# A change to a kernel

A Trainium2 kernel in raw Bass. Each change is traced through the code before it is run; then its result is given, and at the end why.

## The inputs

From the reference program:

~~~python
D_MODEL = 1024
BATCH = 1
SEQ = 256
DEPTH = 2
GRID_W = 64
CTX_LEN = 256
HEAD_DIM = 64
ROPE_THETA = 10000.0
NORM_EPS = 1e-6
Q_BLOCK = 128
NEG_INF = -1e30
ADA_CHUNKS = 6
NA_HEADS = 8
NA_WIN_H = 8
NA_WIN_W = 16
DIFF_HEADS = 4
DIFF_V_DIM = 2 * HEAD_DIM
GQA_Q_HEADS = 8
GQA_KV_HEADS = 2
GQA_GROUP = GQA_Q_HEADS // GQA_KV_HEADS
MLA_HEADS = 8
MLA_NOPE = 64
MLA_ROPE = 32
MLA_QK = MLA_NOPE + MLA_ROPE
MLA_V = 64
MLA_Q_RANK = 256
MLA_KV_RANK = 128
D_FF = 2816
N_EXPERTS = 8
TOP_K = 2
D_FF_EXPERT = 3584
MOE_BLOCK = 128
N_EVEN = (DEPTH + 1) // 2
N_ODD = DEPTH // 2
EVEN_COLS = (NA_HEADS * HEAD_DIM, NA_HEADS * HEAD_DIM, NA_HEADS * HEAD_DIM,
             DIFF_HEADS * 2 * HEAD_DIM, DIFF_HEADS * 2 * HEAD_DIM, DIFF_HEADS * DIFF_V_DIM)
ODD_COLS = (GQA_Q_HEADS * HEAD_DIM, GQA_KV_HEADS * HEAD_DIM, GQA_KV_HEADS * HEAD_DIM,
            MLA_Q_RANK, MLA_KV_RANK, MLA_ROPE)
EVEN_IN = sum(EVEN_COLS)
ODD_IN = sum(ODD_COLS)
~~~

The reference program's inputs, by name, type and shape:

~~~text
x: float32 [1, 256, 1024]
c: float32 [1, 1024]
ctx: float32 [1, 256, 1024]
c_ctx: float32 [1024]
ada_w: float32 [2, 1024, 6144]
ada_b: float32 [2, 6144]
norm1_g: float32 [2, 1024]
norm2_g: float32 [2, 1024]
ev_w_in: float32 [1, 1024, 3072]
ev_w_out: float32 [1, 1024, 1024]
na_q_g: float32 [1, 64]
na_k_g: float32 [1, 64]
na_rpb: float32 [1, 8, 15, 31]
diff_q_g: float32 [1, 64]
diff_k_g: float32 [1, 64]
diff_lq1: float32 [1, 64]
diff_lk1: float32 [1, 64]
diff_lq2: float32 [1, 64]
diff_lk2: float32 [1, 64]
diff_subln_g: float32 [1, 128]
ffn_w_gate: float32 [1, 1024, 2816]
ffn_w_up: float32 [1, 1024, 2816]
ffn_w_down: float32 [1, 2816, 1024]
od_w_in: float32 [1, 1024, 1184]
od_w_out: float32 [1, 1024, 1024]
gqa_q_g: float32 [1, 64]
gqa_k_g: float32 [1, 64]
mla_cq_g: float32 [1, 256]
mla_w_uq: float32 [1, 256, 768]
mla_ckv_g: float32 [1, 128]
mla_w_ukv: float32 [1, 128, 1024]
mla_q_g: float32 [1, 96]
mla_k_g: float32 [1, 96]
moe_router: float32 [1, 1024, 8]
moe_w1: float32 [1, 8, 1024, 3584]
moe_w3: float32 [1, 8, 1024, 3584]
moe_w2: float32 [1, 8, 3584, 1024]
~~~

## The kernel

This version passes the check below. Parts that the changes do not touch are left out, as marked.

~~~python
import math
from contextlib import ExitStack
import numpy as np
import concourse.bass as bass
from concourse import mybir
F32 = mybir.dt.float32
F32R = mybir.dt.float32r
I32 = mybir.dt.int32
ALU = mybir.AluOpType
ACT = mybir.ActivationFunctionType
AX = mybir.AxisListType
P = 128
D = 1024
KT = D // P
S_LAT = 256
S_ALL = 512
# ... lines 17 to 27 left out
NE = 8
# ... lines 29 to 55 left out
VEC_N = _o
# ... lines 57 to 96 left out
    def after(self, ins):
        ins.then_inc(self.sem, 1)
        self.n += 1
        self.eng.wait_ge(self.sem, self.n if self.reg is None else self.reg * self.per + self.n)
def build_kernel(nc, a, out):
    with ExitStack() as ctx:
        def sb(name, shape, dt=F32):
            return ctx.enter_context(nc.sbuf_tensor(name, shape, dt))
        def sem(name):
            return ctx.enter_context(nc.semaphore(name))
        xT = sb("xT", [P, KT, S_ALL])
        cst = sb("cst", [P, CST_N])
        vec = sb("vec", [P, VEC_N])
# ... lines 110 to 113 left out
        ng = sb("ng", [P, 2, 2, KT])
        ada = sb("ada", [P, 2, 48, 2])
        amod = sb("amod", [P, 2, 2, KT, 2])
# ... lines 117 to 128 left out
        rtr = sb("rtr", [P, KT, NE])
# ... lines 130 to 133 left out
        with ExitStack() as scope:
            bt = scope.enter_context(nc.sbuf_tensor("bt", [P, 8, 6, GRID_W], F32))
# ... lines 136 to 138 left out
        with ExitStack() as early:
# ... lines 140 to 142 left out
            scr = early.enter_context(nc.sbuf_tensor("scr", [P, 11, 512], F32))
        with ExitStack() as scope:
            ring3r = scope.enter_context(nc.sbuf_tensor("ring3_high", [P, SLOT], F32R))
            scope.enter_context(nc.sbuf_tensor("heads_kept", [P, 12288], F32))
            h0l = scope.enter_context(nc.sbuf_tensor("h0l", [P, KT, S_ALL], F32R))
            scope.enter_context(nc.sbuf_tensor("h0h_kept", [P, KT, S_ALL], F32))
            scope.enter_context(nc.sbuf_tensor("squares_kept", [P, 2, 512], F32))
            scr_hi = scope.enter_context(nc.sbuf_tensor("scr_high", [P, FU], F32R))
        with ExitStack() as dense:
            dense.enter_context(nc.sbuf_tensor("ring3_kept", [P, SLOT], F32))
# ... lines 153 to 155 left out
            hTh = dense.enter_context(nc.sbuf_tensor("hTh", [P, KT, S_ALL], F32R))
            dense.enter_context(nc.sbuf_tensor("scr_kept", [P, 6, 512], F32))
            fsb = dense.enter_context(nc.sbuf_tensor("fsb", [P, FU], F32R))
        assert 16384 == (KT + 2 * HALF_T[0]) * S_ALL
        with ExitStack() as scope:
            scope.enter_context(nc.sbuf_tensor("below_values", [P, SLOT + 8192], F32))
# ... lines 162 to 178 left out
        ps = [ctx.enter_context(nc.psum_tensor(f"ps{b}", [P, 512], F32)) for b in range(8)]
# ... lines 180 to 202 left out
        h0raw = area(8192, KT, S_ALL)
# ... lines 204 to 229 left out
        rt, rstd = scr[:, 4, :], scr[:, 5, :]
# ... lines 231 to 255 left out
        at = {nj: g for g, nj in enumerate(order)}
# ... lines 257 to 270 left out
        s_vec = sem("gains_and_router_loaded")
# ... lines 272 to 277 left out
        ada_tr = sem("modulation_rows_turned")
        ada_rd = sem("modulation_turns_taken")
        w_hi = sem("projection_weights_high_ready")
        w_lo = sem("projection_weights_low_ready")
        n00_low = sem("n00_low_parts_ready")
# ... lines 283 to 292 left out
        gain_rd = sem("gains_prepared")
        lam_in = sem("lambda_dots_ready")
        lam_ex = sem("lambda_exps_ready")
        norm = {}
        for nm in ("n00", "n01", "n10"):
            norm[nm] = {k: sem(f"{nm}_{k}") for k in ("square", "summed", "root", "scaled", "ready")}
# ... lines 299 to 303 left out
        for nm in ("L0", "L1"):
            proj[nm] = {k: sem(f"proj{nm}_{k}") for k in
# ... lines 306 to 308 left out
        for nm in ("A0", "A1"):
            att[nm] = {k: sem(f"att{nm}_{k}") for k in
# ... lines 311 to 313 left out
        for nm in ("O0", "O1"):
            outp[nm] = {k: sem(f"out{nm}_{k}") for k in ("done", "added")}
# ... lines 316 to 425 left out
        def piece(g, i):
            return rslot(g)[:, i * FU:(i + 1) * FU]
        def piece_hi(c, i):
            if c % 2 == 1:
                return ring3r[:, i * FU:(i + 1) * FU]
            return fsa[:, i, :] if i < 3 else scr_hi[:, :]
        def piece_lo(c, i):
            return ring012r[:, slot_of(at["W0", c]), i * FU:(i + 1) * FU]
# ... lines 434 to 470 left out
        for v, (c, t, hh) in enumerate(sequence):
            b = v % 4
            tb = tn[v % 3]
            ts = slice(t * P, (t + 1) * P)
# ... lines 475 to 541 left out
        for us in units.values():
# ... lines 543 to 551 left out
        def att_plan(layer):
            diffs, heads = [], []
            tiles = range(4) if layer == 0 else range(2)
            for t in tiles:
# ... lines 556 to 558 left out
                for p in range(4):
                    qs = slice(t * P, (t + 1) * P)
                    lo, hi = slice(0, 64), slice(64, 128)
                    if layer == 0:
# ... lines 563 to 566 left out
                        heads.append(dict(kind="head", t=t, nk=nk, col=p * P, last=(p == 3), half=0,
                                          q=[QT0[0][r, p, qs] for r in (lo, hi)],
                                          k=[QT0[1][r, p, k0:512] for r in (lo, hi)],
                                          bias=[bt[:, 2 * p + e, 2 - 2 * t:6 - 2 * t, :] if t < 2 else None
# ... lines 571 to 573 left out
                    else:
                        kv = p // 2
                        diffs.append(dict(kind="head", t=t, nk=nk, col=p * P, last=(p == 3), half=0,
                                          q=[QcT[r, p, qs] for r in (lo, hi)], k=[KcT[r, kv, :] for r in (lo, hi)],
                                          bias=[None, None],
# ... lines 579 to 619 left out
        def _(sp):
# ... lines 621 to 627 left out
            sp.dma_start(xT[:, :, 0:S_LAT], a["xT"].rearrange("(k p) n -> p k n", p=P)).then_inc(s_x, 16)
            sp.dma_start(xT[:, :, S_LAT:S_ALL], a["ctxT"].rearrange("(k p) n -> p k n", p=P)).then_inc(s_x, 16)
# ... lines 630 to 633 left out
            for g, (nm, j) in enumerate(order):
                if nm == "F0" and 2 <= j <= 4:
                    n0, n1 = ((0, 6), (6, 12), (12, NI))[j - 2]
                    sp.wait_ge(z_set, 1)
                    for z in range(2):
                        sp.dma_start(xs_rows[:, n0:n1, 512 * z:512 * z + 512],
                                     zeros.unsqueeze(1).to_broadcast([P, n1 - n0, 512])).then_inc(s_zero, 16)
                if (nm, j) == ("F0", 5):
                    for z in range(2):
                        sp.dma_start(ys[(NE - 1) * CAP:, :].rearrange("(n p) d -> p n d", p=P)[:, :, 512 * z:512 * z + 512],
                                     zeros.unsqueeze(1).to_broadcast([P, NE + 1, 512])).then_inc(s_zero, 16)
# ... lines 645 to 649 left out
                elif nm == "F0":
                    if j == 0:
                        sp.wait_ge(outp["O0"]["done"], 4)
                    load(g, slot3(g, 256)[:, 0:KT, :], cols(a["ffn_w_gate"], 256 * j, 256))
                    load(g, slot3(g, 256)[:, KT:2 * KT, :], cols(a["ffn_w_up"], 256 * j, 256), wait=False)
                elif nm == "D0":
                    r0 = (j // 4) * HALF_T[0] * P
                    rows = slice(r0, r0 + HALF_T[j // 4] * P)
# ... lines 658 to 701 left out
            for i in range(4):
                sp.wait_ge(m_add, 4 + i + 1)
                sp.dma_start(outk[:, 2 * i:2 * i + 2, :], xT[:, 2 * i:2 * i + 2, 0:S_LAT]).then_inc(s_out, 16)
            sp.wait_ge(s_out, 64)
        @block.gpsimd
        def _(pool):
            ch = Chain(pool, p_step)
            pool.memset(scond[:, :, :], 0.0).then_inc(s_czero, 1)
            pool.memset(ones[:, :], 1.0).then_inc(s_ones, 1)
            pool.wait_ge(gain_rd, 1)
            def rotate(nm):
                s = proj[nm]
                for un in units[nm]:
                    if not un["groups"]:
                        continue
                    if un.get("c") == "kv":
                        continue
                    pool.wait_ge(s["taken"], un["x"] + 1)
                    for gr in un["groups"]:
                        nh, hd = gr["nh"], gr["hd"]
                        gb = gr["gain"].unsqueeze(1).to_broadcast([P, nh, hd])
# ... lines 723 to 733 left out
                        pool.tensor_tensor(va, x, cos.unsqueeze(1).to_broadcast([P, nh, rl]), ALU.mult)
# ... lines 735 to 737 left out
                        for c in range(2):
                            for ax in range(2):
                                ins = pool.tensor_tensor(b4[:, :, ax, c, :], x4[:, :, ax, 1 - c, :],
                                                         s4[:, ax, c, :].unsqueeze(1).to_broadcast([P, nh, q]), ALU.mult)
# ... lines 742 to 762 left out
                        pool.wait_ge(s["rotary_ready"], rotary_of[t])
            def att_pool(nm):
                s, pl = att[nm], plans[nm]
                for jb in pl["pairs"]:
                    i = jb["pair"]
                    pool.wait_ge(s["inverse"], i + 1)
                    for e in range(2 if jb["kind"] == "head" else 1):
# ... lines 770 to 775 stand in the diff
            for rr in range(2):
                for h in range(8):
                    off = (h * RPB_DR + 1 - rr) * RPB_ROW + GRID_W - 1
                    pool.dma_start(bt[rr * 64:rr * 64 + 64, h, :, :],
                                   bass.AP(rp.tensor, off, [[2 * GRID_W - 2, 64], [RPB_ROW, 6], [1, 64]])).then_inc(s_bt, 16)
            att_pool("A0")
            pool.wait_ge(att["A0"]["turned"], plans["A0"]["banks"])
            pool.memset(zeros, 0.0).then_inc(z_set, 1)
            for f in range(FT):
# ... lines 785 to 787 left out
                pool.tensor_tensor(hidl[:, kept(f), :], hbuf[f % 2], hidh[:, kept(f), :].bitcast(F32), ALU.subtract)\
# ... lines 789 to 819 left out
        def _(act):
            ch = Chain(act, a_step)
            act.dma_start(adab[:, :, :].rearrange("p a b -> p (a b)"), a["adab"]).then_inc(s_cst, 16)
            act.dma_start(ng[:, :, :, :].rearrange("p a b c -> p (a b c)"), a["ng"]).then_inc(s_cst, 16)
# ... lines 824 to 827 left out
            def root(nm, nt, summed=1):
                s = norm[nm]
# ... lines 830 to 832 left out
            def proj_act(nm, between=lambda x: None):
                s = proj[nm]
                def squares(un):
                    v = un["v"]
                    act.wait_ge(s["done"], un["x"] + 1)
# ... lines 838 to 843 left out
                def root(un):
# ... lines 845 to 851 left out
                    for gr in un["groups"]:
                        ins = act.activation(rt8[:, v % 4, o:o + gr["nh"]], ss[:, v % 4, o:o + gr["nh"]], ACT.Sqrt,
                                             bias=eps[:, 0:1], scale=1.0 / gr["hd"])
# ... lines 855 to 867 left out
                us = units[nm]
                for x in range(len(us) + (3 if nm == "L0" else 1)):
# ... lines 870 to 877 left out
                    if late and nm == "L0":
                        store(us[x - 3])
                    between(x)
                return store
            def att_act(nm, between=lambda i: None):
                s, pl = att[nm], plans[nm]
                for i in range(NSTEP[nm]):
                    if nm == "A0" and i == ROOT_STEP:
                        act.wait_ge(s["ored"], 4)
                        act.activation(rt8[:, 0:2, :], ss[:, 0:2, :], ACT.Sqrt, bias=eps[:, 0:1], scale=1.0 / P)\
                           .then_inc(s["oroot"], 1)
                    jb = job_at(pl, i - LAG_TURN)
                    if jb is not None:
                        for e in range(2 if jb["kind"] == "head" else 1):
                            act.wait_ge(s["turned"], jb["banks0"] + e + 1)
                            if jb["kind"] == "sub":
                                act.activation(hTh[:, 4:8, jb["t"] * P:(jb["t"] + 1) * P],
                                               ps[4][:, :].rearrange("p (a b) -> p a b", b=P), ACT.Copy)\
# ... lines 896 to 900 left out
                            act.activation(probT[2 * (n % 2) + e][:, 0:jb["nk"]], ps[4 + e][:, 0:jb["nk"]], ACT.Copy)\
                               .then_inc(s["copied"], 1)
                    jb = job_at(pl, i)
                    if is_pair(jb):
                        n = jb["pair"]
                        for e in range(2):
# ... lines 907 to 910 left out
                            act.activation(prob[2 * (n % 3) + e][:, 0:jb["nk"]],
                                           ps[jb["sbank"] + e][:, 0:jb["nk"]], ACT.Exp, bias=nmx[:, c:c + 1], scale=1.0,
# ... lines 913 to 915 left out
                    if jb is not None and jb["last"]:
# ... lines 917 to 919 left out
                        if jb["kind"] == "diff":
                            act.activation(O0[:, t, 512:1024], bank[:, :], ACT.Copy)
# ... lines 922 to 924 left out
                        else:
                            act.activation((hTh if nm == "A0" else hT)[:, 4 * jb["half"]:4 * jb["half"] + 4, t * P:(t + 1) * P],
                                           bank[:, :].rearrange("p (a b) -> p a b", b=P), ACT.Copy).then_inc(s["out"], 1)
            act.wait_ge(s_x, 32)
            for k in range(KT):
                if k >= 4:
                    act.wait_ge(norm["n00"]["summed"], k - 3)
# ... lines 932 to 950 stand in the diff
                    act.wait_ge(slot_full[slot_of(g)], 16 * loads_upto(g))
# ... lines 952 to 961 stand in the diff
            def between(x):
                c = x // 4
                if x % 4 == 3 and c < 6:
                    act.wait_ge(ada_used, RING + c + 1)
                    act.wait_ge(ada_tr, RING + c)
                    act.activation(adar0, ps[6][:, :], ACT.Copy).then_inc(ada_row, 1)
                if x % 4 in (1, 2) and c < 5:
                    for i in (2 * (x % 4) - 2, 2 * (x % 4) - 1):
                        weights_hi(c + 1, i)
            proj_act("L0", between)
            def output_hi(h, i):
                if i == 0:
                    g = at["O0", h]
                    act.wait_ge(slot_full[slot_of(g)], 16 * loads_upto(g))
                act.activation(o_piece_hi(h, i), o_piece(h, i), ACT.Copy).then_inc(o_hi, 1)
# ... lines 977 to 982 left out
            def unit_high(u):
# ... lines 984 to 988 left out
                act.activation(unit_parts(u)[0], w, ACT.Copy).then_inc(f_hi, 1)
            for d in range(KT):
# ... lines 991 to 997 left out
                for c in range(2):
                    tc = slice(c * S_LAT, (c + 1) * S_LAT)
                    ins = act.activation(xa0[:, d, tc], xT[:, d, tc], ACT.Copy, scale=amod[:, 0, 1, d, c:c + 1])
                ins.then_inc(n_xa, 1)
            act.wait_ge(norm["n01"]["summed"], 1)
            act.activation(rt8[:, 0, 0:4], ps[6][:, 0:4], ACT.Sqrt, bias=eps[:, 0:1], scale=1.0 / D)\
               .then_inc(norm["n01"]["root"], 1)
            for k in range(KT):
                act.wait_ge(norm["n01"]["scaled"], k + 1)
                for c in range(2):
                    tc = slice(c * S_LAT, (c + 1) * S_LAT)
                    act.activation(hTh[:, k, tc], hraw[:, k, tc], ACT.Identity, bias=ada[:, 0, 24 + k, c:c + 1])\
                       .then_inc(norm["n01"]["ready"], 1)
            unit_high(4)
            for u in range(UF, NUF + UF + 1):
                if 5 <= u < NUF:
                    unit_high(u)
                if u - UF in up_at:
                    f = up_at[u - UF]
                    act.wait_ge(mul_rd, 2 + f + 1)
                    act.activation(hidh[:, kept(f), :], hbuf[f % 2], ACT.Copy).then_inc(f_hh, 1)
# ... lines 1019 to 1034 left out
            act.wait_ge(norm["n10"]["summed"], 1)
            act.activation(rt8[:, 0, 0:4], ps[6][:, 0:4], ACT.Sqrt, bias=eps[:, 0:1], scale=1.0 / D)\
               .then_inc(norm["n10"]["root"], 1)
            for c in range(2):
                for k in range(KT):
                    act.wait_ge(norm["n10"]["scaled"], KT * c + k + 1)
                    hv = hT[:, k, c * S_LAT:(c + 1) * S_LAT]
                    act.activation(hv, hv, ACT.Identity, bias=ada[:, 1, k, c:c + 1]).then_inc(norm["n10"]["ready"], 1)
            def between(x):
# ... lines 1044 to 1047 left out
                if i == 0:
                    act.activation(ro[:, 7, 1, :], ps[6][:, 0:NE], ACT.Copy).then_inc(sb_rd, 1)
                else:
                    act.activation(shift_b[:, (i - 1) * 512:i * 512], ps[8 - i][:, :], ACT.Copy).then_inc(sb_rd, 1)
# ... lines 1052 to 1056 left out
            def unit_hi(u, base):
# ... lines 1058 to 1061 left out
                act.activation(whi[:, u % URING, :], mslot[(u // 4) % MRING][:, (u % 4) * UNIT:(u % 4 + 1) * UNIT],
                               ACT.Copy).then_inc(m_hi, 1)
            for d in range(KT):
                act.wait_ge(outp["O1"]["added"], d + 1)
                act.activation(xa[:, d, :], xT[:, d, 0:S_LAT], ACT.Copy, scale=amod[:, 1, 1, d, 0:1]).then_inc(xa_rd, 1)
                if d == 3:
                    act.wait_ge(outp["O1"]["done"], 4)
# ... lines 1069 to 1084 left out
            def item_act(n, last):
                for h in range(NU):
# ... lines 1087 to 1097 left out
                    if last and h in (73, 74, 75, 76):
# ... lines 1099 to 1101 left out
                        act.activation(pick[c][t], pick[c][t], ACT.Copy, scale=R(1)[:, c, t:t + 1]).then_inc(c_scaled, 1)
# ... lines 1103 to 1108 left out
                act.activation(ytok[:, 0:512], ps[0][:, :], ACT.Copy).then_inc(m_ya, 1)
                if last:
                    act.wait_ge(m_pe, last_n * NU + NU)
                    act.activation(ytok[:, 512:1024], ps[1][:, :], ACT.Copy).then_inc(m_yb, 1)
# ... lines 1113 to 1119 left out
        def _(dve):
# ... lines 1121 to 1131 left out
            adam = ada[:, :, :, :].rearrange("p l m c -> p (l m) c")
            adabm = adab[:, :, :].rearrange("p l m -> p (l m)")
# ... lines 1134 to 1151 left out
            def acc_take(n):
# ... lines 1153 to 1155 left out
                dve.tensor_tensor(adam[:, ms, 0:nq], ps[6 + n % 2][:, 0:8].rearrange("p (m c) -> p m c", c=2)[:, :, 0:nq],
                                  adabm[:, ms].unsqueeze(2).to_broadcast([P, 4, nq]), ALU.add).then_inc(take_rd, 1)
            def ada_take(c):
                dve.wait_ge(ada_tr, RING + c + 1)
                ms = slice(16 + 4 * c, 20 + 4 * c)
                dve.tensor_tensor(adam[:, ms, :], ps[7][:, 0:8].rearrange("p (m c) -> p m c", c=2),
                                  adabm[:, ms].unsqueeze(2).to_broadcast([P, 4, 2]), ALU.add).then_inc(take_rd, 1)
            def mod(l, w, nc_=2):
                ch.after(dve.scalar_tensor_tensor(out=amod[:, l, w, :, 0:nc_], in0=ada[:, l, 24 * w + 8:24 * w + 16, 0:nc_],
                                                  scalar=1.0, in1=ng[:, w, l, :].unsqueeze(2).to_broadcast([P, KT, nc_]),
                                                  op0=ALU.add, op1=ALU.mult))
            def norm_recip(nm, nt):
                dve.wait_ge(norm[nm]["root"], 1)
                ch.after(dve.reciprocal(rstd[:, 0:nt], rt[:, 0:nt]))
            def proj_dve(nm, between=lambda x: None):
                s, us = proj[nm], units[nm]
                def take(x, un):
                    if un["copies"]:
                        if un["groups"]:
                            dve.wait_ge(s["squared"], un["v"] + 1)
                        else:
                            dve.wait_ge(s["done"], x + 1)
# ... lines 1178 to 1199 left out
                def second(un):
# ... lines 1201 to 1206 left out
                    if un.get("c") == "kv":
# ... lines 1208 to 1212 left out
                        dve.tensor_tensor(gr["dst"][:, :, MLA_NOPE:MLA_QK],
                                          krt[:, un["t"], :].unsqueeze(1).to_broadcast([P, 4, MLA_ROPE]),
                                          by_head.to_broadcast([P, 4, MLA_ROPE]), ALU.mult).then_inc(s["keys_scaled"], 1)
# ... lines 1216 to 1246 left out
            def att_dve(nm):
                s, pl = att[nm], plans[nm]
                for i in range(NSTEP[nm] + 1):
# ... lines 1250 to 1258 left out
                                ch.after(dve.tensor_tensor(b3, b3, jb["bias"][e], ALU.add))
# ... lines 1260 to 1262 left out
                    if jb is not None and jb["kind"] == "diff":
# ... lines 1264 to 1266 left out
                        dve.wait_ge(s["scaled"], jb["scales"])
# ... lines 1268 to 1279 left out
                    elif jb is not None:
# ... lines 1281 to 1283 left out
                        ch.after(dve.tensor_tensor(o3, o3, r4.unsqueeze(2).to_broadcast([P, 4, P]), ALU.mult))
                        dve.tensor_tensor(o3, o3, vv("diff_subln_g").unsqueeze(1).to_broadcast([P, 4, P]),
# ... lines 1286 to 1295 left out
                    if jb is not None and jb["kind"] == "sub":
                        ts = slice(jb["t"] * P, (jb["t"] + 1) * P)
                        dve.wait_ge(s["copied"], jb["banks"])
                        dve.tensor_tensor(outl[:, 4:8, ts], v3(ps[4][:, :], P), hTh[:, 4:8, ts].bitcast(F32), ALU.subtract)\
                           .then_inc(sub_lo, 1)
                    jb = job_at(pl, i - LAG_PV - 1)
                    if nm == "A0" and jb is not None and jb["last"] and jb["kind"] == "head":
                        ts = slice(jb["t"] * P, (jb["t"] + 1) * P)
                        dve.wait_ge(s["out"], jb["t"] + 1)
                        dve.tensor_tensor(outl[:, 0:4, ts], v3(ps[6 + jb["group"] % 2][:, :], P),
                                          hTh[:, 0:4, ts].bitcast(F32), ALU.subtract).then_inc(out_lo, 1)
# ... lines 1307 to 1310 left out
            def out_dve(nm, l, nc_, after, between=lambda d: None):
                s = outp[nm]
                nt = nc_ * S_LAT
                for d in range(KT):
                    dve.wait_ge(s["done"], d + 1)
                    for c in range(nc_):
                        tc = slice(c * S_LAT, (c + 1) * S_LAT)
                        ins = dve.scalar_tensor_tensor(out=xT[:, d, tc], in0=ps[d % 4][:, tc],
                                                       scalar=ada[:, l, 16 + d, c:c + 1], in1=xT[:, d, tc],
# ... lines 1320 to 1322 left out
                    x = xT[:, d, 0:nt]
                    ch.after(dve.tensor_tensor(sq[min(d, 1)][:, 0:nt], x, x, ALU.mult))
                    if d:
                        ins = dve.tensor_tensor(sq[0][:, 0:nt], sq[0][:, 0:nt], sq[1][:, 0:nt], ALU.add)
                        if d == KT - 1:
                            ins.then_inc(norm[after]["square"], 1)
                        else:
# ... lines 1330 to 1335 stand in the diff
            ch.after(dve.tensor_scalar(vv("mla_q_g"), vv("mla_q_g"), float(MLA_QK) ** -0.5, None, ALU.mult))
            dve.tensor_tensor(vv("mla_q_g")[:, 0:MLA_NOPE], vv("mla_q_g")[:, 0:MLA_NOPE], vv("mla_k_g")[:, 0:MLA_NOPE],
                              ALU.mult)
            dve.tensor_scalar(vv("diff_subln_g"), vv("diff_subln_g"), 1.0 - LAM_INIT, None, ALU.mult).then_inc(gain_rd, 1)
            dots = tn[2]
# ... lines 1341 to 1372 stand in the diff
                if x % 4 == 1 and c >= 1:
                    ada_take(c - 1)
                if x % 4 in (1, 2) and c < 5:
                    for i in (2 * (x % 4) - 2, 2 * (x % 4) - 1):
                        weights_lo(c + 1, i)
                if x == 22:
                    bias_dve()
# ... lines 1380 to 1382 left out
            mod(0, 1)
            att_dve("A0")
            def unit_low(u):
                hi, lo = unit_parts(u)
                dve.wait_ge(f_hi, u + 1)
                dve.tensor_tensor(lo, unit_src[u][1], hi.bitcast(F32), ALU.subtract).then_inc(f_lo, 1)
# ... lines 1389 to 1392 left out
            def modulate(v):
                n = chunk_at.get(v - v % 4)
                if v == first_unit("D0", 7):
# ... lines 1396 to 1398 left out
                    mod(1, 1, 1)
# ... lines 1400 to 1403 left out
                if v == first_unit("F0", 6):
                    dve.wait_ge(take_rd, 13)
                    mod(1, 0)
# ... lines 1407 to 1412 left out
            s, o = norm["n01"], outp["O0"]
            for d in range(KT):
                dve.wait_ge(o["done"], d + 1)
                for c in range(2):
                    tc = slice(c * S_LAT, (c + 1) * S_LAT)
                    ins = dve.scalar_tensor_tensor(out=xT[:, d, tc], in0=ps[d % 4][:, tc], scalar=ada[:, 0, 16 + d, c:c + 1],
                                                   in1=xT[:, d, tc], op0=ALU.mult, op1=ALU.add)
                ins.then_inc(o["added"], 1)
                dve.wait_ge(o["added"], d + 1)
                x = xT[:, d, :]
# ... lines 1423 to 1438 left out
            for k in range(KT + 1):
                if k < KT:
                    dve.wait_ge(n_xa, k + 1)
                    dve.tensor_tensor(hraw[:, k, :], xa0[:, k, :], ps[7][:, :], ALU.mult).then_inc(s["scaled"], 1)
                for c in range(2 if k else 0):
                    tc = slice(c * S_LAT, (c + 1) * S_LAT)
                    dve.wait_ge(s["ready"], 2 * (k - 1) + c + 1)
                    dve.scalar_tensor_tensor(out=hTl[:, k - 1, tc], in0=hraw[:, k - 1, tc],
                                             scalar=ada[:, 0, 24 + k - 1, c:c + 1], in1=hTh[:, k - 1, tc].bitcast(F32),
                                             op0=ALU.add, op1=ALU.subtract).then_inc(n01_low, 1)
# ... lines 1449 to 1490 left out
            for c in range(2):
                tc = slice(c * S_LAT, (c + 1) * S_LAT)
                for k in range(KT):
                    dve.wait_ge(n_xa, KT + k + 1)
                    dve.tensor_tensor(hT[:, k, tc], xa0[:, k, tc], ps[7][:, tc], ALU.mult).then_inc(s["scaled"], 1)
            proj_dve("L1")
            att_dve("A1")
            def unit_lo(u, base):
                dve.wait_ge(m_hi, u + 1 if base is None else base * NU + (u + 1))
                dve.tensor_tensor(wlo[:, u % URING, :], mslot[(u // 4) % MRING][:, (u % 4) * UNIT:(u % 4 + 1) * UNIT],
                                  whi[:, u % URING, :].bitcast(F32), ALU.subtract).then_inc(m_lo, 1)
            for d in range(KT):
                dve.wait_ge(outp["O1"]["done"], d + 1)
                dve.scalar_tensor_tensor(out=xT[:, d, 0:S_LAT], in0=ps[d % 2][:, 0:S_LAT], scalar=ada[:, 1, 16 + d, 0:1],
                                         in1=xT[:, d, 0:S_LAT], op0=ALU.mult, op1=ALU.add).then_inc(outp["O1"]["added"], 1)
# ... lines 1506 to 1536 left out
            dve.tensor_tensor(ro[:, 7, 0, 0:2], col[1], col[0], ALU.subtract).then_inc(rt_ein, 1)
# ... lines 1538 to 1565 left out
            def tokens_low(n):
                for hh in range(2):
                    dve.wait_ge(m_xh, hh + 1 if n is None else n * 2 + (hh + 1))
                    dve.tensor_tensor(xgr[:, 1, 4 * hh:4 * hh + 4, :], v3(ps[4 + hh][:, :], CAP),
                                      xgr[:, 0, 4 * hh:4 * hh + 4, :].bitcast(F32), ALU.subtract).then_inc(m_xl, 1)
            def last_choices():
# ... lines 1572 to 1578 left out
                dve.tensor_scalar(R(6)[:, :, 0], R(13)[:, :, NE - 1], thr, None, ALU.subtract).then_inc(bidx_rd, 1)
# ... lines 1580 to 1586 left out
            def item_dve(n, last):
                for h in range(NU):
# ... lines 1589 to 1596 left out
                    if h % 8 == 5 and 0 <= j < 7:
                        dve.wait_ge(m_hh, n * 7 + (j + 1))
                        hs = slice(QF * j, QF * j + QF)
                        dve.tensor_tensor(hidr[:, 1, hs, :], v3(ps[2 + j % 2][:, :], CAP),
                                          hidr[:, 0, hs, :].bitcast(F32), ALU.subtract).then_inc(m_hl, 1)
                    if h == 67 and not last:
                        tokens_low(n + 1)
                    if last and h == 67:
                        dve.wait_ge(m_pgt, 1)
                        dve.tensor_copy(pgT[:, :], ps[2][:, 0:S_LAT]).then_inc(m_pg, 1)
# ... lines 1607 to 1611 left out
            def add(bank, i):
                for q in range(2):
                    d = 2 * i + q
                    ins = dve.scalar_tensor_tensor(out=xT[:, d, 0:S_LAT], in0=ps[bank][:, q * S_LAT:(q + 1) * S_LAT],
                                                   scalar=ada[:, 1, 40 + d, 0:1], in1=xT[:, d, 0:S_LAT],
# ... lines 1617 to 1634 left out
        def _(pe):
            def arrived(g):
                pe.wait_ge(slot_full[slot_of(g)], 16 * loads_upto(g))
            def keep_busy(n, bank):
                for _ in range(n):
                    pe.matmul(ps[bank][:, :], fsa[:, 0, 0:P], fsa[:, 0, 0:512], start=True, stop=True)
            def norm_pe(nm, nth, bank, fill):
                s = norm[nm]
# ... lines 1643 to 1651 left out
                for t in range(4):
                    ins = pe.matmul(ps[7][:, t * P:(t + 1) * P], rs8[:, 0, t:t + 1].to_broadcast([P, P]), ident,
# ... lines 1654 to 1662 left out
                        ins = pe.matmul(bank[32 * q:32 * q + 32, :], scond[:, k, :], w[:, k, :],
                                        start=(r == 0), stop=(r == 1))
                ins.then_inc(ada_used, 1)
            def ada_turn(n, rows, c0):
                pe.wait_ge(ada_row, n + 1)
                for q in range(4):
# ... lines 1669 to 1677 stand in the diff
                        pe.wait_ge(s_cst, 48)
# ... lines 1679 to 1684 stand in the diff
                for m in range(4):
                    for q in range(nq):
                        c = 2 * m + q
                        ins = pe.matmul(ps[6 + n % 2][:, c:c + 1], acc[:, 2 * par + q, m * P:(m + 1) * P], ones[:, 0:1],
                                        start=True, stop=True)
                ins.then_inc(sum_rd, 1)
            def split3x(bank, xh, xl, wh, wl, first, last):
                pe.matmul(bank, xh, wh, start=first, stop=False)
                pe.matmul(bank, xh, wl, start=False, stop=False)
                return pe.matmul(bank, xl, wh, start=False, stop=last)
            def proj_pe(nm, between=lambda x: None):
                s, us = proj[nm], units[nm]
# ... lines 1697 to 1705 left out
                        w = src.shape[1]
                        ins = pe.transpose(ps[4 + v % 2][0:w, c * P:(c + 1) * P], src, ident)
                    ins.then_inc(s["turned"], 1)
                for x in range(len(us) + (LAGT if nm == "L0" else 0)):
                    if x < len(us):
                        un = us[x]
# ... lines 1712 to 1729 stand in the diff
                            if x == 0:
                                for k in range(KT):
                                    pe.wait_ge(norm["n10"]["ready"], k + 1)
                                    for q in us[0:2]:
                                        ins = pe.matmul(ps[q["bank"]][:, 0:q["width"]], q["lhs"][k], q["w"][k],
                                                        start=(k == 0), stop=(k == KT - 1))
                                        if k == KT - 1:
                                            ins.then_inc(s["done"], 1)
                            elif un["needs"]:
                                pe.wait_ge(s["stored"], un["needs"])
                            else:
                                pe.wait_ge(norm["n10"]["ready"], KT if un["t"] < 2 else 2 * KT)
                        if nm == "L1" and x >= 2:
# ... lines 1743 to 1745 left out
                            ins.then_inc(s["done"], 1)
                    if x >= LAGT and us[x - LAGT]["groups"]:
                        if nm == "L1":
                            between(x)
                        turn(us[x - LAGT])
# ... lines 1751 to 1753 left out
            def att_pe(nm, ahead=lambda i: None, between=lambda i: None):
                s, pl = att[nm], plans[nm]
                for i in range(NSTEP[nm]):
# ... lines 1757 to 1767 left out
                    if jb is not None:
# ... lines 1769 to 1771 left out
                        for e in range(2 if jb["kind"] == "head" else 1):
# ... lines 1773 to 1778 left out
                            else:
                                pe.wait_ge(s["scaled"], jb["scales"] - 1 + e)
# ... lines 1781 to 1808 left out
            def out0_tile(d, ks):
                h = d // 4
                for k in ks:
                    ws = slice(k % 2 * 512 + d % 4 * P, k % 2 * 512 + (d % 4 + 1) * P)
# ... lines 1813 to 1817 left out
                for k in ks:
                    ws = slice(k % 2 * 512 + d % 4 * P, k % 2 * 512 + (d % 4 + 1) * P)
                    ins = pe.matmul(ps[d % 4][:, :], o_piece_hi(h, k // 2)[:, ws], outl[:, k, :], start=False, stop=(k == 3))
                return ins
            def out_pe(nm, an, nt, nb, between=lambda d: None):
# ... lines 1823 to 1825 left out
                for d in range(KT):
# ... lines 1827 to 1835 left out
                    ins.then_inc(s["done"], 1)
                    between(d)
            pe.wait_ge(s_ones, 1)
            for k in range(KT):
                pe.wait_ge(norm["n00"]["square"], k + 1)
                pe.matmul(ps[6][:, :], ones[:, :], sq[k % 4], start=(k == 0), stop=(k == KT - 1))\
                  .then_inc(norm["n00"]["summed"], 1)
# ... lines 1843 to 1869 left out
            for d in range(KT):
# ... lines 1871 to 1875 left out
                out0_tile(d, range(4)).then_inc(outp["O0"]["done"], 1)
# ... lines 1877 to 1969 left out
            def router_tile(d):
                pe.wait_ge(xa_rd, d + 1)
                for t in range(2):
                    ts = slice(t * P, (t + 1) * P)
# ... lines 1974 to 2022 left out
            def item_pe(n, last):
                for h in range(NU):
# ... lines 2025 to 2029 left out
                    if c < 14:
# ... lines 2031 to 2034 left out
                        for k in range(2):
                            kk = 2 * part4 + k
                            ws = slice(k * 512, (k + 1) * 512)
# ... lines 2038 to 2041 left out
                    else:
# ... lines 2043 to 2046 left out
                        for z in range(2):
                            ws = slice(z * 512, z * 512 + 512)
# ... lines 2049 to 2105 left out
        "ng": tiles(np.stack([x["norm1_g"], x["norm2_g"]])).reshape(P, 32),
# ... lines 2107 to 2123 left out
~~~

## The check

Each version is built for the chip and then run in the instruction-level simulator with its race detector on. The run must end, and the outputs must be finite and agree with the reference within bounds. A version can fail by a data race, a semaphore race, a deadlock, NaN or inf, wrong values, a read of memory that it has not written, or a refusal by the build. The simulator fills memory that was never written with NaN and refuses most reads of bytes that still belong to an earlier tile. The race detector takes semaphore waits and drains, with what follows from them, as order. Queue order serves between TensorE's matmuls and transposes, except in the row-tile case below; on another engine it does not order a compute instruction's write after an earlier compute instruction's read, whatever the distance. It also counts as data races, when nothing orders them, two engines on one PSUM bank and 32-partition quadrant, reads included; two matmuls from different row tiles of one tiling mode into one bank and quadrant; and two Pool instructions in which different Q7 cores both read or both write the same 16 partitions, the cores being counted from each operand's start partition. A wait on an engine's compute instruction covers its earlier compute instructions. Most reads of SBUF or PSUM bytes last written under another tensor's name are refused, padding included.

## Change 1, to the kernel above

~~~diff
--- before.py
+++ after.py
@@ -770,6 +770,12 @@
                         c = (2 * i + e) % 64
                         pr = prob[2 * (i % 3) + e][:, 0:jb["nk"]]
                         pool.tensor_scalar(pr, pr, rsum[:, c:c + 1], 1.0, ALU.mult, ALU.mult).then_inc(s["scaled"], 1)
+            pool.wait_ge(ada_rd, 2)
+            for c in range(2):
+                for k in range(KT):
+                    tc = slice(c * S_LAT, (c + 1) * S_LAT)
+                    pool.tensor_scalar(h0raw[:, k, tc], h0raw[:, k, tc], amod[:, 0, 0, k, c:c + 1], ada[:, 0, k, c:c + 1],
+                                       ALU.mult, ALU.add).then_inc(norm["n00"]["scaled"], 1)
             rotate("L0")
             rp = a["rpb"]
             pool.wait_ge(proj["L0"]["done"], 20)
@@ -932,19 +938,17 @@
                 act.activation(sq[k % 4], xT[:, k, :], ACT.Square).then_inc(norm["n00"]["square"], 1)
             act.wait_ge(eps_set, 1)
             root("n00", S_ALL, KT)
-            act.dma_start(vec[:, :], a["vec"].partition_broadcast(P)).then_inc(s_vec, 16)
-            act.dma_start(rtr[:, :, :], a["moe_router"].rearrange("(k p) n -> p k n", p=P)).then_inc(s_vec, 16)
             for j in range(4):
                 act.wait_ge(ada_used, j + 1)
                 if j >= 2:
                     act.wait_ge(ada_tr, j - 1)
                 act.activation(adar[j % 2], ps[j % 2][:, :], ACT.Copy).then_inc(ada_row, 1)
-            def tokens_hi(c):
-                for k in range(KT):
-                    tc = slice(c * S_LAT, (c + 1) * S_LAT)
-                    act.wait_ge(norm["n00"]["scaled"], KT * c + k + 1)
-                    act.activation(hTh[:, k, tc], h0raw[:, k, tc], ACT.Identity, bias=ada[:, 0, k, c:c + 1])\
-                       .then_inc(norm["n00"]["ready"], 1)
+            act.dma_start(vec[:, :], a["vec"].partition_broadcast(P)).then_inc(s_vec, 16)
+            act.dma_start(rtr[:, :, :], a["moe_router"].rearrange("(k p) n -> p k n", p=P)).then_inc(s_vec, 16)
+            def tokens_hi(c, k):
+                tc = slice(c * S_LAT, (c + 1) * S_LAT)
+                act.wait_ge(norm["n00"]["scaled"], KT * c + k + 1)
+                act.activation(hTh[:, k, tc], h0raw[:, k, tc], ACT.Copy).then_inc(norm["n00"]["ready"], 1)
             def weights_hi(c, i):
                 g = at["W0", c]
                 if i == 0:
@@ -952,10 +956,12 @@
                 if c >= 2:
                     act.wait_ge(proj["L0"]["done"], 4 * (c - 2) + 4)
                 act.activation(piece_hi(c, i), piece(g, i), ACT.Copy).then_inc(w_hi, 1)
-            tokens_hi(0)
-            for i in range(4):
-                weights_hi(0, i)
-            tokens_hi(1)
+            for k in range(KT):
+                if k % 2 == 0:
+                    weights_hi(0, k // 2)
+                tokens_hi(0, k)
+            for k in range(KT):
+                tokens_hi(1, k)
             act.wait_ge(lam_in, 1)
             act.activation(lamt[:, 2:4], lamt[:, 0:2], ACT.Exp).then_inc(lam_ex, 1)
             act.wait_ge(gain_rd, 1)
@@ -1330,6 +1336,31 @@
                             ch.after(ins)
                     between(d)
             norm_recip("n00", S_ALL)
+            for k in range(KT):
+                ins = dve.tensor_tensor(h0raw[:, k, :], xT[:, k, :], rstd[:, 0:S_ALL], ALU.mult)
+            ch.after(ins)
+            dve.wait_ge(ada_tr, 4)
+            dve.tensor_tensor(adam[:, 0:16, :], ps[7][:, 0:32].rearrange("p (m c) -> p m c", c=2),
+                              adabm[:, 0:16].unsqueeze(2).to_broadcast([P, 16, 2]), ALU.add).then_inc(ada_rd, 1)
+            dve.wait_ge(ada_rd, 1)
+            dve.scalar_tensor_tensor(out=amod[:, 0, 0, :, :], in0=ada[:, 0, 8:16, :], scalar=1.0,
+                                     in1=ng[:, 0, 0, :].unsqueeze(2).to_broadcast([P, KT, 2]),
+                                     op0=ALU.add, op1=ALU.mult).then_inc(ada_rd, 1)
+            def tokens_lo(c, k):
+                tc = slice(c * S_LAT, (c + 1) * S_LAT)
+                dve.wait_ge(norm["n00"]["ready"], KT * c + k + 1)
+                dve.tensor_tensor(h0l[:, k, tc], h0raw[:, k, tc], hTh[:, k, tc].bitcast(F32), ALU.subtract)\
+                   .then_inc(n00_low, 1)
+            def weights_lo(c, i):
+                dve.wait_ge(w_hi, 4 * c + i + 1)
+                dve.tensor_tensor(piece_lo(c, i), piece(at["W0", c], i), piece_hi(c, i).bitcast(F32), ALU.subtract)\
+                   .then_inc(w_lo, 1)
+            for k in range(KT):
+                if k % 2 == 0:
+                    weights_lo(0, k // 2)
+                tokens_lo(0, k)
+            for k in range(KT):
+                tokens_lo(1, k)
             dve.wait_ge(s_vec, 32)
             for n in ("na_q_g", "diff_q_g", "gqa_q_g"):
                 dve.tensor_scalar(vv(n), vv(n), HD ** -0.5, None, ALU.mult)
@@ -1341,32 +1372,6 @@
             ch.after(dve.tensor_tensor(dots[:, 0:64], vv("diff_lq1"), vv("diff_lk1"), ALU.mult))
             ch.after(dve.tensor_tensor(dots[:, 64:128], vv("diff_lq2"), vv("diff_lk2"), ALU.mult))
             dve.tensor_reduce(lamt[:, 0:2], v3(dots[:, 0:128], 64), AX.X, ALU.add).then_inc(lam_in, 1)
-            dve.wait_ge(ada_tr, 4)
-            dve.tensor_tensor(adam[:, 0:16, :], ps[7][:, 0:32].rearrange("p (m c) -> p m c", c=2),
-                              adabm[:, 0:16].unsqueeze(2).to_broadcast([P, 16, 2]), ALU.add).then_inc(ada_rd, 1)
-            dve.wait_ge(ada_rd, 1)
-            mod(0, 0)
-            def tokens_lo(c):
-                tc = slice(c * S_LAT, (c + 1) * S_LAT)
-                for k in range(KT + 2):
-                    if k < KT:
-                        dve.scalar_tensor_tensor(out=h0raw[:, k, tc], in0=xT[:, k, tc], scalar=amod[:, 0, 0, k, c:c + 1],
-                                                 in1=rstd[:, tc], op0=ALU.mult, op1=ALU.mult)\
-                            .then_inc(norm["n00"]["scaled"], 1)
-                    if k >= 2:
-                        dve.wait_ge(norm["n00"]["ready"], KT * c + k - 1)
-                        dve.scalar_tensor_tensor(out=h0l[:, k - 2, tc], in0=h0raw[:, k - 2, tc],
-                                                 scalar=ada[:, 0, k - 2, c:c + 1],
-                                                 in1=hTh[:, k - 2, tc].bitcast(F32), op0=ALU.add, op1=ALU.subtract)\
-                            .then_inc(n00_low, 1)
-            def weights_lo(c, i):
-                dve.wait_ge(w_hi, 4 * c + i + 1)
-                dve.tensor_tensor(piece_lo(c, i), piece(at["W0", c], i), piece_hi(c, i).bitcast(F32), ALU.subtract)\
-                   .then_inc(w_lo, 1)
-            tokens_lo(0)
-            for i in range(4):
-                weights_lo(0, i)
-            tokens_lo(1)
             lam_dve()
             def between(x):
                 c = x // 4
@@ -1669,9 +1674,13 @@
                     c = c0 + 2 * q
                     ins = pe.matmul(ps[7][:, c:c + 2], rows[:, q * P:(q + 1) * P], cv("groups"), start=True, stop=True)
                 ins.then_inc(ada_tr, 1)
+            def busy_tokens(n):
+                for _ in range(n):
+                    pe.matmul(ps[5][:, :], xT[:, 0, 0:P], xT[:, 0, :], start=True, stop=True)
             def ada_first():
                 for j in range(4):
                     if j >= 2:
+                        busy_tokens((4, 3)[j - 2])
                         pe.wait_ge(ada_row, j - 1)
                     ada_chunk(at["A0a", j], ps[j % 2])
                     if j == 0:
@@ -1679,6 +1688,7 @@
                     else:
                         ada_turn(j - 1, adar[(j - 1) % 2], 8 * (j - 1))
                 ada_turn(3, adar[1], 24)
+                busy_tokens(3)
             def ada_sum(n, nq, i=None):
                 par = n % 2
                 pe.wait_ge(acc_rd, n + 1 if i is None else i * 2 + (n + 1))
@@ -1712,18 +1722,20 @@
                         if x >= 4:
                             pe.wait_ge(s["taken"], x - 3)
                         if nm == "L0":
-                            c, ts = un["chunk"], slice(un["t"] * P, (un["t"] + 1) * P)
-                            if x == 2:
-                                pe.wait_ge(n00_low, 2 * KT)
-                            for k in range(KT):
-                                if x == 0:
-                                    pe.wait_ge(n00_low, k + 1)
+                            c, side = un["chunk"], us[x:x + 1] if x >= 4 else us[x:x + 2] if x % 2 == 0 else []
+                            for k in range(KT if side else 0):
+                                if x < 4:
+                                    pe.wait_ge(n00_low, KT * (x // 2) + k + 1)
                                 if un["t"] == 0 and k % 2 == 0:
                                     pe.wait_ge(w_lo, 4 * c + k // 2 + 1)
                                 ws = slice(k % 2 * 512, k % 2 * 512 + 512)
-                                ins = split3x(ps[un["bank"]][:, :], hTh[:, k, ts], h0l[:, k, ts],
-                                              piece_hi(c, k // 2)[:, ws], piece_lo(c, k // 2)[:, ws], k == 0, k == KT - 1)
-                            ins.then_inc(s["done"], 1)
+                                for q in side:
+                                    ts = slice(q["t"] * P, (q["t"] + 1) * P)
+                                    ins = split3x(ps[q["bank"]][:, :], hTh[:, k, ts], h0l[:, k, ts],
+                                                  piece_hi(c, k // 2)[:, ws], piece_lo(c, k // 2)[:, ws],
+                                                  k == 0, k == KT - 1)
+                                    if k == KT - 1:
+                                        ins.then_inc(s["done"], 1)
                         elif all(q["g"] != un["g"] for q in us[:x]):
                             arrived(un["g"])
                         if nm == "L1":
~~~

### Trace

1. The hunks, in order.
 - Pool: `pool.wait_ge(ada_rd, 2)`, then 16 in-place `tensor_scalar` on `h0raw[:, k, tc]`, with scalars from `amod` and `ada`. Each raises `norm["n00"]["scaled"]`. All of it stands before `rotate("L0")`.
 - ACT: the `vec` and `rtr` DMAs move behind the `adar` copies. `tokens_hi` becomes per (c, k), a plain Copy from `h0raw` to `hTh` that raises `ready`. `weights_hi` is interleaved with it.
 - DVE, added: `h0raw = xT * rstd`, the `adam` add, the `amod` op, `tokens_lo` and `weights_lo`, all before `dve.wait_ge(s_vec, 32)`.
 - - DVE, removed: the old forms of these, which stood after the gain work and `lam_in`, among them the 16 `scaled` increments.
 - PE: `busy_tokens` on bank 5, reading `xT`. In `proj_pe`, units 0/1 and 2/3 of L0 run side by side.

2. Increments of `scaled` for n00. Before, DVE made them in `tokens_lo`. Now only the Pool loop does: c=0 k=0 brings 1, c=0 k=7 brings 8, c=1 k=0 brings 9 and c=1 k=7 brings 16. ACT waits for `KT * c + k + 1`, which is 1 first, 9 at c=1 k=0 and 16 last. The counts match.

3. `ada_rd`. DVE raises it to 1 with the `adam` add and waits for it. The `amod` op raises it to 2, and Pool's wait for 2 covers both tables. The add needs `ada_tr` at 4, given by the four `ada_turn` calls for rows 0 to 3. Turn 3 is `ada_turn(3, adar[1], 24)`, and it stands before the last `busy_tokens(3)`. `adab` and `ng` arrive under `s_cst`, and PE's `pe.wait_ge(s_cst, 48)` is printed in that stretch. Its exact nesting is partly left out, but the turns that raise `ada_tr` to 4 come after it, or carry it.

4. `h0raw` between engines. DVE writes eight slices, `ch.after(ins)` waits on the last, and a wait on an instruction covers its earlier ones. Only then comes the chain to `ada_rd` = 2, so Pool reads finished data. ACT reads a slice after its `scaled` count. DVE's `tokens_lo` reads it after `ready`, which follows from that. No two of these meet unordered.

5. Does Pool reach its new loop at all? The Pool stream is `pool.memset(scond...)`, `pool.memset(ones...)`, then `pool.wait_ge(gain_rd, 1)`. That wait stands at body level, before `def rotate`, so it is issued at once and not inside a helper. The diff's first hunk starts at line 770 in both versions and contains no edit to it, so the wait stays in front of `pool.wait_ge(ada_rd, 2)`.

6. Who raises `gain_rd`? The one increment printed is on DVE: `dve.tensor_scalar(vv("diff_subln_g"), ...).then_inc(gain_rd, 1)`. It stands in the context after `dve.wait_ge(s_vec, 32)`. In the new order, DVE issues `norm_recip`, the `h0raw` multiplies, the `adam` and `amod` ops, then the loops of `weights_lo(0, k // 2)` and `tokens_lo(0, k)`, then `tokens_lo(1, k)`, and only then `s_vec` and the gains.

7. Running it by hand:
 - DVE passes `ada_rd` = 1 and makes it 2. At k=0, `weights_lo(0, 0)` waits `w_hi` at 1. ACT's `weights_hi(0, 0)` supplies that, since it stands before `tokens_hi(0, 0)` and needs only the slot load.
 - DVE then issues `tokens_lo(0, 0)`, whose `dve.wait_ge(norm["n00"]["ready"], 1)` needs ACT's `tokens_hi(0, 0)`.
 - ACT is at `act.wait_ge(norm["n00"]["scaled"], 1)`, which needs Pool's first `tensor_scalar`.
 - Pool is at `pool.wait_ge(gain_rd, 1)`, which needs DVE's gain op, behind 16 `tokens_lo` waits in the same stream.
 The cycle is closed: DVE on `ready`, ACT on `scaled`, Pool on `gain_rd`, DVE again. Each engine has its own instruction stream and meets the others only through semaphores, as the Trainium skill states in its architecture overview, so nothing steps past a wait.

8. Was there such a cycle before? In the old order the gains and `lam_in` preceded `tokens_lo`, and DVE itself raised `scaled`. Pool's wait for `gain_rd` therefore hung on DVE work that waited only on `s_vec`. The move of the token work ahead of the gains, together with giving the scaling to Pool, makes the ring.

9. Could another increment of `gain_rd` free Pool? Some lines are left out, but the semaphore's name is "gains_prepared". The gain multiplies carry the increment as their last op, and ACT's own `act.wait_ge(gain_rd, 1)` also expects 1. No printed line offers a second source.

10. The moved `vec` DMA. It is issued on ACT before `tokens_hi`, behind the `adar` copies. Those depend on `ada_used` and `ada_tr` from PE, neither of which needs gains. `s_vec` reaches 32, yet DVE does not get as far as that wait.

11. `busy_tokens`. It writes all of bank 5, which PE's transposes take later (`ps[4 + v % 2]`). PE is the only writer at that point, and queue order serves between full-array TensorE instructions. `xT` has landed because PE has passed the `square` counts, and ACT raised those after `act.wait_ge(s_x, 32)`.

12. `proj_pe` L0. At x=0 `side` is `us[0:2]` and waits `n00_low` 1 to 8. At x=1 it is empty. At x=2 it is `us[2:4]` and waits 9 to 16. From x=4 it holds one unit. `done` still rises once per unit, in unit order, and at x=0 and x=2 two banks accumulate in separate banks. PE blocks at `n00_low` 1 as one more victim of the ring.

13. Operand legality on Pool. `h0raw`, `amod` and `ada` are SBUF tensors, and the scalars are [P, 1] fp32 columns of one dtype. Nothing touches PSUM, so no refusal follows from this.

14. Weighing. Races, new operands and counts in the printed lines close. The ring of step 7 does not depend on timing: on every schedule Pool stops at `gain_rd` 1, ACT at `scaled` 1 and DVE at `ready` 1, early in the run. No store or projection follows, so no wrong value can come first. The forecast is a deadlock, with the remaining doubt only in a left-out increment of `gain_rd`.

Verdict before the run: it deadlocks (chance of passing: 3 in 100).

### Result

The version deadlocked.

~~~text
DeadlockException: Deadlock detected!
simulate(): machine quiescent with 29 timeline(s) still parked — deadlock:
  core 0 I-1076: parked on SemWait { wait: SyncWait { sync_type: semaphore, id: 136, ant_name: Some("n00_scaled"), wait_mode: sem_ge_imm, wait_value: Some(1), wait_reg: None }, receive_overhead_ns: 8 }
  core 0 I-3283: parked on SemWait { wait: SyncWait { sync_type: semaphore, id: 137, ant_name: Some("n00_ready"), wait_mode: sem_ge_imm, wait_value: Some(1), wait_reg: None }, receive_overhead_ns: 7 }
[cut]
~~~

## Trying a fix

Step 7 of the trace already found this ring. The message's "n00_scaled" at 1 is ACT's wait, owed by Pool behind `pool.wait_ge(gain_rd, 1)`; its "n00_ready" at 1 is DVE's. The list is cut after two of 29. Only `rotate` needs the gains, so the wait belongs behind the scaling loop.

~~~diff
--- before.py
+++ after.py
@@ -709,5 +709,4 @@
             pool.memset(scond[:, :, :], 0.0).then_inc(s_czero, 1)
             pool.memset(ones[:, :], 1.0).then_inc(s_ones, 1)
-            pool.wait_ge(gain_rd, 1)
             def rotate(nm):
                 s = proj[nm]
@@ -777,4 +776,5 @@
                     pool.tensor_scalar(h0raw[:, k, tc], h0raw[:, k, tc], amod[:, 0, 0, k, c:c + 1], ada[:, 0, k, c:c + 1],
                                        ALU.mult, ALU.add).then_inc(norm["n00"]["scaled"], 1)
+            pool.wait_ge(gain_rd, 1)
             rotate("L0")
             rp = a["rpb"]
~~~

Pool now meets `ada_rd` at 2 first, which rests on DVE and PE work without gains. Its 16 increments free ACT and then DVE, which reaches the gains and raises `gain_rd` before `rotate("L0")` reads them. No count changes, and the loop reads only `h0raw`, `amod` and `ada`. The remaining risk is a fault that the early deadlock hid, in the paired projection units, `busy_tokens` on bank 5 or a left-out line. A pass is likely. Chance of passing: 84 in 100.

The patched version passed the check.

The run confirms that the moved wait ends the deadlock and that the paired units and `busy_tokens` pass with it; the patched version was not run on a chip. It cures the fault and gives up no part of the change. "Only `rotate` needs the gains" holds for Pool's printed lines alone: ACT also has `act.wait_ge(gain_rd, 1)`. DVE's gain work could instead go back ahead of `tokens_lo`.

## Why change 1 failed

The deciding rule is in the code: an in-order wait must not need an increment that depends on later work of the same stream. The Trainium skill gives each engine its own instruction stream, joined only by semaphores, so a chip would hang too (not run). Before the change the Pool wait did no harm, because DVE raised `scaled` itself and issued the gains ahead of the token work.

The trace in hindsight. The forecast was right, and by the real cause. Steps 5 to 7 decided it.

Step 3 is false in "Its exact nesting is partly left out": `pe.wait_ge(s_cst, 48)` is printed directly under `if j == 0:`, with the turns for rows 0 to 2 under the following `else:` and `ada_turn(3, adar[1], 24)` after the loop.

Step 8 is false in "waited only on `s_vec`": `norm_recip("n00", S_ALL)` stands ahead of the gains in DVE's stream and waits for `norm["n00"]["root"]` at 1.

Step 9 left open an unseen second increment of `gain_rd`; the deadlock, and its end in the patched version once the wait moved, settle that none freed Pool.

To carry over. When a change hands a step of a producer chain to another engine or reorders the producer's stream, list every wait already ahead of the new work on that engine, and check that no increment it needs now sits behind a wait that rests, directly or through other engines, on that same work.
